# A change to a kernel

A Trainium2 kernel in Tile. Each change is traced through the code before it is run; then its result is given, and at the end why.

## The inputs

From the reference program:

~~~python
D_MODEL = 1024
BATCH = 1
SEQ = 1024
DEPTH = 2
CTX_LEN = 256
GRID_W = 64
HEAD_DIM = 64
ROPE_BASE = 10000.0
EPS = 1e-6
NEG_INF = -1e30
ATTN_SCALE = HEAD_DIM ** -0.5
Q_BLOCK = 128
N_EVEN = (DEPTH + 1) // 2
N_ODD = DEPTH // 2
A_HEADS = 8
A_KV_HEADS = 2
A_GROUP = A_HEADS // A_KV_HEADS
WINDOW = 128
A_WIDTH = A_HEADS * HEAD_DIM
B_HEADS = 4
B_VDIM = 2 * HEAD_DIM
B_WIDTH = B_HEADS * B_VDIM
EVEN_SPLITS = (A_WIDTH, A_KV_HEADS * HEAD_DIM, A_KV_HEADS * HEAD_DIM, A_WIDTH,
               B_HEADS * 2 * HEAD_DIM, B_HEADS * 2 * HEAD_DIM, B_WIDTH, B_WIDTH)
EVEN_IN = sum(EVEN_SPLITS)
G_HEADS = 4
G_DK = (D_MODEL // 2) // G_HEADS
G_DV = D_MODEL // G_HEADS
G_RANK = 16
G_TAU = 16.0
G_CHUNK = 64
ODD_SPLITS = (G_HEADS * G_DK, G_HEADS * G_DK, G_HEADS * G_DV, G_HEADS * G_DV, G_RANK, G_RANK)
ODD_IN = sum(ODD_SPLITS)
kernel_name = 'hybrid_window_diff_gla_prefix_dit'
_drawn_inputs = setup_inputs
def setup_inputs(seed: int = 0) -> dict:
    key = jax.random.key(seed)
    ks = jax.random.split(key, 32)
    f32 = jnp.float32
    def nrm(k, shape, scale):
        return jax.random.normal(k, shape, f32) * scale
    def gain(k, shape):
        return 1.0 + 0.1 * jax.random.normal(k, shape, f32)
    D = D_MODEL
    return {
        'x': nrm(ks[0], (BATCH, SEQ, D), 1.0),
        'c': nrm(ks[1], (BATCH, D), 1.0),
        'ctx': nrm(ks[2], (BATCH, CTX_LEN, D), 1.0),
        'c_ctx': nrm(ks[3], (D,), 1.0),
        'adaln_w': nrm(ks[4], (DEPTH, D, 3 * D), 0.5 * D ** -0.5),
        'adaln_b': nrm(ks[5], (DEPTH, 3 * D), 0.02),
        'norm_g': gain(ks[6], (DEPTH, D)),
        'w_out': nrm(ks[7], (DEPTH, D, D), D ** -0.5),
        'ab_w_in': nrm(ks[8], (N_EVEN, D, EVEN_IN), D ** -0.5),
        'a_q_norm': gain(ks[9], (N_EVEN, HEAD_DIM)),
        'a_k_norm': gain(ks[10], (N_EVEN, HEAD_DIM)),
        'a_sink': nrm(ks[11], (N_EVEN, A_HEADS), 0.5),
        'b_q_norm': gain(ks[12], (N_EVEN, HEAD_DIM)),
        'b_k_norm': gain(ks[13], (N_EVEN, HEAD_DIM)),
        'b_lambda_q1': nrm(ks[14], (N_EVEN, HEAD_DIM), 0.1),
        'b_lambda_k1': nrm(ks[15], (N_EVEN, HEAD_DIM), 0.1),
        'b_lambda_q2': nrm(ks[16], (N_EVEN, HEAD_DIM), 0.1),
        'b_lambda_k2': nrm(ks[17], (N_EVEN, HEAD_DIM), 0.1),
        'b_subln': gain(ks[18], (N_EVEN, B_VDIM)),
        'gla_w_in': nrm(ks[19], (N_ODD, D, ODD_IN), D ** -0.5),
        'gla_wa_f': nrm(ks[20], (N_ODD, G_RANK, G_HEADS * G_DK), G_RANK ** -0.5),
        'gla_ba_f': nrm(ks[21], (N_ODD, G_HEADS * G_DK), 0.1),
        'gla_wa_b': nrm(ks[22], (N_ODD, G_RANK, G_HEADS * G_DK), G_RANK ** -0.5),
        'gla_ba_b': nrm(ks[23], (N_ODD, G_HEADS * G_DK), 0.1),
        'gla_out_norm': gain(ks[24], (N_ODD, G_DV)),
    }
def setup_inputs(seed=0):
    import zlib
    import numpy as np
    out = dict(_drawn_inputs(seed))
    spreads = {}
    factors = {'a_q_norm': 8.0,
     'a_k_norm': 8.0,
     'a_sink': 8.0,
     'b_q_norm': 8.0,
     'b_k_norm': 8.0,
     'b_lambda_q1': 64.0,
     'b_lambda_k1': 8.0,
     'b_lambda_q2': 8.0,
     'b_lambda_k2': 5.396,
     'b_subln': 4.632,
     'gla_ba_f': 8.0,
     'gla_wa_b': 2.781,
     'gla_ba_b': 8.0,
     'gla_out_norm': 2.992}
    for name, (base, spread) in spreads.items():
        noise = np.random.default_rng([zlib.crc32(name.encode()), seed]).standard_normal(out[name].shape)
        drawn = base * np.exp(spread * noise) if base else spread * noise
        out[name] = jnp.asarray(drawn.astype(out[name].dtype))
    for name, factor in factors.items():
        out[name] = (out[name] * factor).astype(out[name].dtype)
    return out
~~~

## The kernel

This version passes the check below. Parts that the changes do not touch are left out, as marked.

~~~python
import math
from contextlib import ExitStack
import numpy as np
import concourse.bass as bass
import concourse.tile as tile
from concourse import mybir
from concourse.masks import make_identity
F32 = mybir.dt.float32
F32R = mybir.dt.float32r
BF16 = mybir.dt.bfloat16
I32 = mybir.dt.int32
AF = mybir.ActivationFunctionType
ALU = mybir.AluOpType
AX = mybir.AxisListType
PSUM = bass.MemoryType.PSUM
P = 128
D = 1024
KB = 8
NT = 10
NX = 8
# ... lines 21 to 24 left out
def f(ap):
    return ap.bitcast(F32)
def drain(g):
    for _ in g:
        pass
# ... lines 30 to 35 left out
def merge(fg, scale, bg):
    owed = 0.0
    for w in fg:
        owed += w * scale
        while owed > 0 and bg is not None:
            c = next(bg, None)
            if c is None:
                bg = None
            else:
                owed -= c
    if bg is not None:
        drain(bg)
class K:
    def __init__(self, tc, es, a):
        self.tc, self.nc, self.es, self.a = tc, tc.nc, es, a
# ... lines 51 to 54 left out
    def pool(self, name, bufs=1, **k):
        return self.es.enter_context(self.tc.tile_pool(name=name, bufs=bufs, **k))
    def st(self, pool, shape, tag, dt=F32, bufs=None):
        k = {} if bufs is None else {"bufs": bufs}
        return pool.tile(shape, dt, tag=tag, name=self.nm(tag), **k)
# ... lines 60 to 62 left out
        self.ps = self.pool("ps", space=PSUM)
# ... lines 64 to 73 left out
    def condition(self, c):
# ... lines 75 to 78 left out
        nc.scalar.activation(th, self.ccol, AF.Tanh, scale=0.5)
        sl = self.st(c, [P, KB, 2], "csl")
        nc.vector.scalar_tensor_tensor(sl, th, 1.0, self.ccol, op0=ALU.add, op1=ALU.mult)
        self.s32 = self.st(c, [P, KB, 16, 2], "s32")
        nc.vector.tensor_scalar(self.s32, sl.unsqueeze(2).to_broadcast([P, KB, 16, 2]), 0.5, None, op0=ALU.mult)
# ... lines 84 to 88 left out
            for j in range(4):
                nc.gpsimd.affine_select(out=self.sel[:, s, :], in_=self.sel[:, s, :], compare_op=ALU.not_equal,
                                        fill=1.0, base=-(32 * j + s), pattern=[[0, P]], channel_multiplier=1)
    def rsqrt(self, out, x):
        self.nc.gpsimd.tensor_tensor(out, x, self.mhalf[: x.shape[0], : x.shape[1]], op=ALU.pow)
# ... lines 94 to 115 stand in the diff
    def adaln_later(self, stage, pool):
# ... lines 117 to 123 stand in the diff
    def adaln_cols(self, layer, rows, n):
        nc, c = self.nc, self.cp
        sh = self.st(c, [P, 2, KB], f"sh{layer}")
        ga = self.st(c, [P, 2, KB], f"ga{layer}")
        for q in range(n // P):
            tp = self.st(self.ps, [P, 4, P], "T", bufs=2)
            nc.tensor.transpose(tp[:, 0, :], rows[:, q * P:(q + 1) * P], self.ident)
            tv = tp[:, 0, :].rearrange("p (j r) -> p j r", r=32)
            for j in range(4):
# ... lines 133 to 135 left out
                elif b < 2 * KB:
                    nc.vector.tensor_scalar(ga[:, :, b - KB], tv[:, j, 0:2], 1.0, self.ng[:, layer, b - KB:b - KB + 1],
                                            op0=ALU.add, op1=ALU.mult)
        return sh, ga
    def adaln_gate(self, rows, c0, n, s, pool, tag):
        nc = self.nc
        g = self.st(pool, [P, D], tag)
        for x in range(0, D, 256):
            col = 2048 + x
            j, o = (col - c0) // n, (col - c0) % n
            pb = self.st(self.ps, [P, 512], "T", bufs=2)
            nc.tensor.matmul(pb[:, 0:256], lhsT=self.sel[32 * j:32 * j + 32, s, :],
                             rhs=rows[32 * j:32 * j + 32, o:o + 256], start=True, stop=True,
                             tile_position=(32 * j, 0))
            nc.scalar.copy(g[:, x:x + 256], pb[:, 0:256])
        return g
    def norm_tile(self, pool, x, xn):
        nc = self.nc
        ss = self.st(pool, [P, 1], "nss", bufs=4)
        nc.scalar.activation(xn, x, AF.Square, accum_out=ss)
# ... lines 156 to 159 left out
        nc.vector.tensor_scalar(xn, x, r, None, op0=ALU.mult)
    def transpose_tile(self, xT, t, xn):
        nc = self.nc
        for h in range(2):
            tp = self.st(self.ps, [P, 4, P], "T", bufs=2)
            for q in range(4):
                k = 4 * h + q
                nc.tensor.transpose(tp[:, q, :], xn[:, k * P:(k + 1) * P], self.ident)
            nc.scalar.copy(xT[:, 4 * h:4 * h + 4, t * P:(t + 1) * P], tp)
    def split_h(self, pool, hp, xT, s, sh, ga):
        nc = self.nc
        for k in range(KB):
            h32 = self.st(pool, [P, 256], "h32", bufs=2)
            nc.vector.tensor_scalar(h32, xT[:, k, :], ga[:, s, k:k + 1], sh[:, s, k:k + 1], op0=ALU.mult, op1=ALU.add)
            nc.scalar.copy(hp[:, 0, k, :], h32)
            nc.vector.tensor_tensor(hp[:, 1, k, :], h32, f(hp[:, 0, k, :]), op=ALU.subtract)
    def mm3(self, ps, lhs, rhs, chunk=0, cost=0):
        nc = self.nc
        n = len(lhs)
        c = 0
        for k in range(n):
            (lh, ll), (rh, rl) = lhs[k], rhs[k]
            for m, (x, y) in enumerate(((lh, rh), (lh, rl), (ll, rh))):
                nc.tensor.matmul(ps, lhsT=x, rhs=y, start=(k == 0 and m == 0), stop=(k == n - 1 and m == 2))
                c += 1
                if chunk and c % chunk == 0:
                    yield chunk * cost
    def mm3a(self, ps, lhs, rhs):
        for _ in self.mm3(ps, lhs, rhs):
            pass
    def split(self, hi, lo, src):
        self.nc.scalar.copy(hi, src)
        self.nc.vector.tensor_tensor(lo, src, f(hi), op=ALU.subtract)
    def layer0(self):
        nc, a, tc = self.nc, self.a, self.tc
        self.hT_d = [tc.dram_tile([P, 2, KB, 256], F32, name=f"hT_d{i}") for i in range(NPAIR)]
# ... lines 196 to 201 stand in the diff
            self.lp = es.enter_context(tc.tile_pool(name="l0b", bufs=1))
            es2 = es.enter_context(ExitStack())
            self.pp = es2.enter_context(tc.tile_pool(name="l0p", bufs=1))
            with ExitStack() as es1:
# ... lines 206 to 213 stand in the diff
                sh, ga = self.adaln_cols(0, rows, 512)
                self.rope_tables(0)
                st = self.l0_state(0)
                get = (self.l0_x, lambda p: self.l0_h(p, sh, ga))
                self.st_w = None
                merge(self.l0_proj(0, st, get), 0.3, self.adaln_later(stage, ap))
            self.ap = es.enter_context(tc.tile_pool(name="l0c", bufs=1, reuse_waits="tile"))
            self.l0_consts()
            for u in range(1, 7):
                if u < 6:
                    st2 = self.l0_state(u)
                    fill = self.l0_proj(u, st2, (None, self.l0_load_h))
                    fc = 55000
                else:
                    st2 = None
                    fill = self.l0_gates()
                    fc = 26000
                att = self.l0_attn_a(u - 1, st) if u < 3 else self.l0_attn_b(u - 3, st)
                merge(att, fc / 10, fill)
                st = st2
        with ExitStack() as es:
            self.op = es.enter_context(tc.tile_pool(name="l0o", bufs=1, reuse_waits="tile"))
            self.l0_out()
    def l0_gains(self):
        nc, a = self.nc, self.a
        gn = self.gain = self.st(self.pp, [P, 8, 64], "gn")
        nc.sync.dma_start(gn, a["gains"].to_broadcast([P, 8 * 64]).rearrange("p (a d) -> p a d", a=8))
        for q in (0, 2):
            nc.vector.tensor_scalar(gn[:, 2 * q:2 * q + 2, :], gn[:, 2 * q:2 * q + 2, :], 0.125, None, op0=ALU.mult)
# ... lines 243 to 290 left out
    def l0_load_h(self, p):
        hp = self.h_tile()
        self.nc.sync.dma_start(f(hp), self.hT_d[p][:])
        return hp
    def l0_x(self, p):
        nc, a, ap = self.nc, self.a, self.ap
        self.xn[p] = []
        for i in (2 * p, 2 * p + 1):
# ... lines 299 to 301 left out
            xn = self.st(ap, [P, D], "xn", bufs=2)
            self.norm_tile(ap, x, xn)
            self.xn[p].append(xn)
    def l0_h(self, p, sh, ga):
        xT = self.st(self.ap, [P, KB, 256], "xT", bufs=1)
        for t in range(2):
            self.transpose_tile(xT, t, self.xn[p][t])
        hp = self.h_tile()
# ... lines 310 to 318 left out
    def l0_proj(self, u, st, get_h):
# ... lines 320 to 324 left out
        nxt = get_h(4)
        rhs = [(x[:, 0, 0:UC], x[:, 1, 0:UC]) for x in w]
        wg = [(x[:, 0, UC:512], x[:, 1, UC:512]) for x in w]
        pend = None
        order = (4, 0, 1, 2, 3)
        for x, p in enumerate(order):
            hp = nxt
            if x < 4:
                if pre:
                    pre(order[x + 1])
                else:
                    nxt = get_h(order[x + 1])
            yield from self.l0_gate(u, p, hp, wg)
            for t in range(2):
# ... lines 339 to 342 left out
                if t == 0 and x < 4 and pre:
                    nxt = get_h(order[x + 1])
                if pend is not None:
                    yield from pend
                pend = self.l0_qkv(famA, i, ps, st)
                next(pend)
        yield from pend
    def l0_gate(self, b, p, hp, wg):
        nc, pp = self.nc, self.pp
        ps = self.st(self.ps, [P, 512], "proj", bufs=2)
# ... lines 353 to 355 left out
        gg = self.st(pp, [P, 5, 64], "qs", bufs=4).rearrange("p a d -> p (a d)")[:, 0:256]
        nc.vector.scalar_tensor_tensor(gg, th, 1.0, ps[:, 0:256], op0=ALU.add, op1=ALU.mult)
        nc.sync.dma_start(self.g_d[:][b * P:(b + 1) * P, p * 256:(p + 1) * 256], gg)
    def l0_gates(self):
        w = [self.load_w(self.a["w_gate"], k, 256) for k in range(KB)]
        for p in range(NPAIR):
            hp = self.l0_load_h(p)
# ... lines 363 to 365 left out
    def l0_qkv(self, famA, i, ps, st):
        nc, pp, lp = self.nc, self.pp, self.lp
# ... lines 368 to 373 left out
        sq = qs()
# ... lines 375 to 382 left out
        xn = qs()
# ... lines 384 to 430 left out
    def l0_attn_a(self, g, st):
        nc, lp, ap = self.nc, self.lp, self.ap
        kk, qs, vs = st["k"], st["q"], st["v"]
        pend = None
        for i in (8, 9, 0, 1, 2, 3, 4, 5, 6, 7):
# ... lines 436 to 440 left out
            for hp in range(2):
                S = self.st(self.ps, [P, 1536], "S")
                pos = []
                for hh in range(2):
                    base = hh * n
                    order = band + [8, 9] if (hh == 1 and nb == 3) else [8, 9] + band
# ... lines 447 to 477 left out
                es = self.st(ap, [P, 2], "aes", bufs=4)
# ... lines 479 to 492 left out
                pend = self.l0_attn_a2(g, i, hp, blocks, pos, hi, lo, wts, vs)
        yield from pend
    def l0_attn_a2(self, g, i, hp, blocks, pos, hi, lo, wts, vs):
        nc, lp, ap = self.nc, self.lp, self.ap
# ... lines 497 to 511 left out
        O = self.st(self.ps, [P, 512], "O")
# ... lines 513 to 524 left out
    def l0_attn_b(self, h, st):
        nc, lp, ap = self.nc, self.lp, self.ap
        kk, qs, vs = st["k"], st["q"], st["v"]
        pend = None
        post = []
        for p in (4, 0, 1, 2, 3):
# ... lines 531 to 533 left out
            pair = dict(p=p, h=h, kc0=kc0, n=n, nb=nb, wts=[], z1=[], vs=vs)
            for t in range(2):
# ... lines 536 to 538 left out
                for s in range(2):
                    S = self.st(self.ps, [P, 1536], "S")
                    rows = slice(64 * s, 64 * s + 64)
# ... lines 542 to 570 left out
                pend = self.l0_attn_b2(pair, t, hi, lo, post)
        yield from pend
        for x in post:
            yield from x
    def l0_attn_b2(self, pair, t, hi, lo, post):
        nc, lp, ap = self.nc, self.lp, self.ap
        nb, wts, vs = pair["nb"], pair["wts"], pair["vs"]
        for j in range(nb // 2):
            if t == 0:
                wts.append(self.st(ap, [P, 2, 2, 256], "wt", F32R, bufs=5))
            tp = self.st(self.ps, [P, 4, P], "T", F32R, bufs=2)
            for b in range(2):
                for x, src in enumerate((hi, lo)):
                    nc.tensor.transpose(tp[:, 2 * b + x, :], src[:, (2 * j + b) * P:(2 * j + b + 1) * P], self.identr)
            (nc.vector.tensor_copy if j % 3 == 2 else nc.scalar.copy)(
                wts[j][:, :, :, t * P:(t + 1) * P], f(tp).rearrange("p (b x) q -> p b x q", b=2))
            yield 0.08
        if t == 0:
            return
        O = self.st(self.ps, [P, 512], "O")
        Ov = O[:, 0:256]
        for b in range(nb):
            v = vs[pair["kc0"] // P + b]
# ... lines 594 to 597 left out
            if b % 2:
                yield 0.03
        sc = self.st(ap, [P, 512], "sc", bufs=2)
        o32, sq = sc[:, 0:256], sc[:, 256:512]
# ... lines 602 to 612 stand in the diff
        for t in range(2):
            nc.vector.scalar_tensor_tensor(rs[:, t:t + 1], sp[:, t:t + 1], 1.0 / 128, pair["z1"][t], op0=ALU.mult,
# ... lines 615 to 624 stand in the diff
                             stop=True)
        y = dg[:, 256:512]
        nc.vector.scalar_tensor_tensor(y, o32, self.subln, bp[:, 0:256], op0=ALU.mult, op1=ALU.mult)
        nc.sync.dma_start(self.oT_d[:][512 + h * P:512 + (h + 1) * P, p * 256:(p + 1) * 256], y)
        yield 0
    def load_wout(self, layer, pool):
        out = []
        for k in range(KB):
            raw = self.st(pool, [P, D], "woraw", bufs=2)
            self.nc.sync.dma_start(raw, self.a["w_out"][layer, k * P:(k + 1) * P, :])
            w = self.st(pool, [P, 2, D], "wo", F32R, bufs=KB)
            self.split(w[:, 0, :], w[:, 1, :], raw)
            out.append(w)
        return out
    def out_tile(self, wo, hl, gt, res, dst):
        nc = self.nc
        for h in range(2):
            ps = self.st(self.ps, [P, 512], "proj", bufs=2)
            sl = slice(512 * h, 512 * h + 512)
            self.mm3a(ps, [(hl[:, 0, k, :], hl[:, 1, k, :]) for k in range(KB)], [(x[:, 0, sl], x[:, 1, sl]) for x in wo])
            nc.vector.tensor_tensor(dst[:, sl], ps, gt[:, sl], op=ALU.mult)
            nc.vector.tensor_tensor(dst[:, sl], dst[:, sl], res[:, sl], op=ALU.add)
    def l0_out(self):
        nc, a = self.nc, self.a
        op = self.op
        wo = self.load_wout(0, op)
        self.h1_d = [self.tc.dram_tile([P, 2, KB, 256], F32, name=f"h1_d{i}") for i in range(NPAIR)]
        rows0 = self.st(op, [P, 256], "ar")
# ... lines 653 to 659 stand in the diff
                i = 2 * p + t
                cols = slice(i * P, (i + 1) * P)
                o = self.st(op, [P, KB, P], "oo", bufs=2)
                nc.sync.dma_start(o, self.oT_d[:][:, cols].rearrange("(b p) q -> p b q", p=P))
                g = self.st(op, [P, KB, P], "og", bufs=2)
                nc.sync.dma_start(g, self.g_d[:][:, cols].rearrange("(b p) q -> p b q", p=P))
                x = self.st(op, [P, D], "xin", bufs=2)
                src = a["x"][i * P:(i + 1) * P, :] if i < NX else a["ctx"][(i - NX) * P:(i - NX + 1) * P, :]
                nc.sync.dma_start(x, src)
                nc.vector.scalar_tensor_tensor(o, o, 0.5, g, op0=ALU.mult, op1=ALU.mult)
                hl = self.st(op, [P, 2, KB, P], "ohl", F32R, bufs=2)
                self.split(hl[:, 0], hl[:, 1], o)
                x1 = self.st(op, [P, D], "x1", bufs=2)
                self.out_tile(wo, hl, gts[0 if i < NX else 1], x, x1)
                if i < NX:
# ... lines 675 to 783 stand in the diff
        nc.sync.dma_start(self.onb, self.a["onorm"].to_broadcast([P, 256]))
        self.tri = []
        one = self.st(lp, [P, P], "kmt", bufs=3)
        nc.gpsimd.memset(one, 1.0)
        for s in (1, -1):
            m = self.st(lp, [P, P], f"tri{s}", I32)
            nc.gpsimd.affine_select(out=m, in_=one, compare_op=ALU.is_ge, fill=0.0, base=0, pattern=[[s, P]],
                                    channel_multiplier=-s)
            self.tri.append(m)
        self.abuf = []
        for i in range(2):
            t = self.st(lp, [P, 2, P], f"abuf{i}")
            nc.gpsimd.memset(t, 0.0)
            self.abuf.append(t)
    def load_w1(self, src, k, ncols):
        nc, lp = self.nc, self.lp
        raw = self.st(lp, [P, ncols], "wraw", bufs=2)
        nc.sync.dma_start(raw, src[:, k, :])
        w = self.st(lp, [P, 2, ncols], "w", F32R, bufs=9)
# ... lines 803 to 823 stand in the diff
                    nc.scalar.copy(kT[:, cols], ps[:, 0:256])
            for t in range(2):
                i = 2 * p + t
# ... lines 827 to 848 stand in the diff
            nc.vector.tensor_tensor(q, qT, e[:, 0:NX * P], op=ALU.mult)
            e2 = self.st(lp, [P, NT * P], "E", bufs=1)
            nc.scalar.activation(e2, Dt, AF.Exp, scale=-1.0 / 16)
            k = self.st(lp, [P, NT * P], f"km{d}")
# ... lines 853 to 858 stand in the diff
        for x in range(NT - 1):
            for d in range(2):
                n = orders[d][x]
                nx = orders[d][x + 1]
                tp = self.st(self.ps, [P, 512], "T", bufs=2)
                nc.tensor.transpose(tp[:, 0:P], km[d][:, n * P:(n + 1) * P], self.ident)
                kt = self.st(lp, [P, P], "kmt", bufs=3)
                nc.scalar.copy(kt, tp[:, 0:P])
                ds = self.st(self.ps, [P, 1536], "S")
                nc.tensor.matmul(ds[:, 0:256], lhsT=kt, rhs=vs[n], start=True, stop=True)
                u = self.st(lp, [P, 256], f"U{d}", bufs=2)
# ... lines 870 to 882 stand in the diff
            av = aps[:, 0:256].rearrange("p (d t) -> p d t", d=2)
            for d in range(2):
                nc.tensor.matmul(av[:, d, :], lhsT=km[d][:, bl], rhs=qm[d][:, bl], start=True, stop=True)
            ab = self.abuf[n % 2]
            for d in range(2):
                nc.vector.copy_predicated(ab[:, d, :], self.tri[d], av[:, d, :])
            at = self.st(lp, [P, P], "at", bufs=2)
            nc.vector.tensor_tensor(at, ab[:, 0, :], ab[:, 1, :], op=ALU.add)
            O = self.st(self.ps, [P, 512], "O")
            Ov = O[:, 0:256]
            nc.tensor.matmul(Ov, lhsT=qm[0][:, bl], rhs=T[0][n], start=True, stop=False)
            nc.tensor.matmul(Ov, lhsT=qm[1][:, bl], rhs=T[1][n], start=False, stop=False)
            nc.tensor.matmul(Ov, lhsT=at, rhs=vs[n], start=False, stop=True)
            sq = self.st(lp, [P, 256], "osq", bufs=1)
            ss = self.st(lp, [P, 1], "oss", bufs=4)
            nc.scalar.activation(sq, Ov, AF.Square, accum_out=ss)
            ms = self.st(lp, [P, 1], "oms", bufs=4)
            nc.vector.tensor_scalar(ms, ss, 1.0 / 256, EPS, op0=ALU.mult, op1=ALU.add)
            r = self.st(lp, [P, 1], "orr", bufs=4)
            self.rsqrt(r, ms)
            y = self.st(lp, [P, 256], "oy", bufs=2)
# ... lines 904 to 909 stand in the diff
        rows1 = self.st(op, [P, 768], "ar1")
        nc.sync.dma_start(rows1, self.r1_d[:])
        self.make_sel(op)
        gt = self.adaln_gate(rows1, 0, 768, 0, op, "gt")
        for i in range(NX):
            y = self.st(op, [P, D], "yin", bufs=2)
            nc.sync.dma_start(y, self.y_d[:][i * P:(i + 1) * P, :])
            x = self.st(op, [P, D], "xin", bufs=2)
            nc.sync.dma_start(x, self.x1_d[:][i * P:(i + 1) * P, :])
            hl = self.st(op, [P, 2, KB, P], "ohl", F32R, bufs=2)
            for hh in range(2):
                tp = self.st(self.ps, [P, 4, P], "T", bufs=2)
# ... lines 922 to 925 left out
                nc.scalar.copy(hl[:, 0, sl, :], tp)
                nc.vector.tensor_tensor(hl[:, 1, sl, :], tp, f(hl[:, 0, sl, :]), op=ALU.subtract)
            o = self.st(op, [P, D], "fo", bufs=2)
            self.out_tile(wo, hl, gt, x, o)
            nc.sync.dma_start(a["out"][i * P:(i + 1) * P, :], o)
def _head_perm():
    r = np.arange(16)
    return np.concatenate([r, 32 + r, 16 + r, 48 + r])
def layout(inputs):
    g = {k: np.asarray(v) for k, v in inputs.items()}
    hp = _head_perm()
# ... lines 937 to 950 left out
    def ph(m):
        n = m.shape[1] // 64
        return m.reshape(D, n, 64)[:, :, hp].reshape(D, n * 64)
    gates = np.concatenate([ga, gb], 1)
    units = []
    for u in range(2):
        units.append(kt(np.concatenate([ph(qa[:, 256 * u:256 * u + 256]), ph(ka[:, 64 * u:64 * u + 64]),
                                        va[:, 64 * u:64 * u + 64], gates[:, P * u:P * u + P]], 1)))
    for h in range(4):
        s = slice(128 * h, 128 * h + 128)
        units.append(kt(np.concatenate([ph(qb[:, s]), ph(kb[:, s]), vb[:, s], gates[:, P * (h + 2):P * (h + 3)]], 1)))
    o["w_unit"] = np.ascontiguousarray(np.stack(units))
    o["w_gate"] = np.ascontiguousarray(kt(gates[:, 6 * P:]))
    sw = np.concatenate([np.arange(32, 64), np.arange(32)])
    gl = []
    for nme in ("a_q_norm", "a_k_norm", "b_q_norm", "b_k_norm"):
        v = g[nme][0][hp]
        gl += [v, v[sw]]
    o["gains"] = np.ascontiguousarray(np.stack(gl).reshape(1, 512))
    o["lam"] = np.ascontiguousarray(np.concatenate(
        [g["b_lambda_q1"][0], g["b_lambda_k1"][0], g["b_lambda_q2"][0], g["b_lambda_k2"][0]]).reshape(1, 256))
    o["sink"] = np.ascontiguousarray(g["a_sink"].reshape(1, 8))
    o["subln"] = np.ascontiguousarray(g["b_subln"].reshape(128, 1))
    w = g["gla_w_in"][0]
    wq, wk, wv, wg, wr = w[:, :512], w[:, 512:1024], w[:, 1024:2048], w[:, 2048:3072], w[:, 3072:]
    o["w_head"] = np.ascontiguousarray(np.stack([kt(np.concatenate(
        [wq[:, 128 * h:128 * h + 128], wk[:, 128 * h:128 * h + 128], wv[:, 256 * h:256 * h + 256],
         wg[:, 256 * h:256 * h + 256]], 1)) for h in range(4)]))
# ... lines 979 to 986 stand in the diff
    ar = (pos // 64).astype(np.float32)[:, None] * inv[None]
    ac = (pos % 64).astype(np.float32)[:, None] * inv[None]
    cos = np.concatenate([np.cos(ar), np.cos(ac)] * 2, 1)
    sin = np.concatenate([-np.sin(ar), -np.sin(ac), np.sin(ar), np.sin(ac)], 1)
    o["rope"] = np.ascontiguousarray(
        np.stack([cos, sin]).astype(np.float32).reshape(2, NX, P, 64).transpose(2, 0, 1, 3))
    return o
def build(nc, aps):
    with tile.TileContext(nc, schedule_with_timeline_sim=True) as tc:
# ... lines 996 to 1003 stand in the diff
    import concourse.bacc as _bacc
    from concourse.bass_utils import run_bass_kernel_spmd as _run
    nc = _bacc.Bacc("TRN2", target_bir_lowering=False, num_devices=1)
    ins = layout(inputs)
# ... lines 1008 to 1010 left out
    aps["out"] = nc.dram_tensor("out", (D, D), F32, kind="ExternalOutput").ap()
    build(nc, aps)
    r = _run(nc, [arrays], core_ids=[0])
    return r.results[0]["out"].reshape(1, D, D)
~~~

## The check

Each version is built for the chip and then run in the instruction-level simulator with its race detector on. The run must end, and the outputs must be finite and agree with the reference within bounds. A version can fail by a data race, a semaphore race, a deadlock, NaN or inf, wrong values, a read of memory that it has not written, or a refusal by the build. The simulator fills memory that was never written with NaN and refuses most reads of bytes that still belong to an earlier tile. Tile gives a tile its slot at its first write; tiles of one tag take their slots in the order in which the code first writes them, while other ready work may be reordered; a deadlock over slots is found when the kernel is built.

## Change 1, to the kernel above

~~~diff
--- before.py
+++ after.py
@@ -94,22 +94,24 @@
     def adaln_rows(self, layer, c0, n, stage, per, psum, out_pool, tag):
         nc, a = self.nc, self.a
         ps = psum()
-        br = stage(n)
+        br = self.st(out_pool, [P, n], "arb")
         for j in range(4):
             nc.sync.dma_start(br[32 * j:32 * j + 32, :],
                               a["adaln_b"][layer:layer + 1, c0 + n * j:c0 + n * (j + 1)].to_broadcast([32, n]))
         for k in range(KB):
+            yield 860 * n / 512
+            w = {}
             for j0 in range(0, 4, per):
-                yield 215 * per * n / 512
-                w = stage(per * n)
-                nc.sync.dma_start(w, a["adaln_w"][layer, k * P:(k + 1) * P, c0 + n * j0:c0 + n * (j0 + per)])
-                for j in range(j0, j0 + per):
-                    for x in range(0, n, 512):
-                        e = min(n, x + 512)
-                        nc.tensor.matmul(ps[32 * j:32 * j + 32, x:e],
-                                         lhsT=self.s32[:, k, :, :].rearrange("p a b -> p (a b)"),
-                                         rhs=w[:, n * (j - j0) + x:n * (j - j0) + e], start=(k == 0),
-                                         stop=(k == KB - 1), tile_position=(0, 32 * j))
+                t = stage(per * n)
+                nc.sync.dma_start(t, a["adaln_w"][layer, k * P:(k + 1) * P, c0 + n * j0:c0 + n * (j0 + per)])
+                for j in range(per):
+                    w[j0 + j] = t[:, n * j:n * j + n]
+            for x in range(0, n, 512):
+                e = min(n, x + 512)
+                for j in range(4):
+                    nc.tensor.matmul(ps[32 * j:32 * j + 32, x:e],
+                                     lhsT=self.s32[:, k, :, :].rearrange("p a b -> p (a b)"), rhs=w[j][:, x:e],
+                                     start=(k == 0), stop=(k == KB - 1), tile_position=(0, 32 * j))
         rows = self.st(out_pool, [P, n], tag)
         nc.vector.tensor_tensor(rows, ps[:, 0:n], br, op=ALU.add)
         return rows
@@ -117,7 +119,7 @@
         psum = lambda: self.st(self.ps, [P, 1536], "S")
         rows = yield from self.adaln_rows(0, 2048, 256, stage, 4, psum, pool, "ar")
         self.nc.sync.dma_start(self.r0_d[:], rows)
-        rows = yield from self.adaln_rows(1, 0, 768, stage, 2, psum, pool, "ar1")
+        rows = yield from self.adaln_rows(1, 0, 768, stage, 1, psum, pool, "ar1")
         self.nc.sync.dma_start(self.r1_d[:], rows)
         self.sh1, self.ga1 = self.adaln_cols(1, rows, 768)
         yield 1300
@@ -196,6 +198,11 @@
         self.oT_d = tc.dram_tile([D, NT * P], F32, name="oT_d")
         self.g_d = tc.dram_tile([D, NT * P], F32, name="g_d")
         self.x1_d = tc.dram_tile([D, D], F32, name="x1_d")
+        self.D_d = tc.dram_tile([P, 8, NT * P], F32, name="D_d")
+        self.y_d = tc.dram_tile([D, D], F32, name="y_d")
+        self.tot = self.st(self.cp, [P, 8, NT], "tot")
+        self.mid = self.st(self.cp, [P, 8, NT], "mid")
+        self.alpha = self.st(self.cp, [P, 8, NT], "alpha")
         self.r0_d = tc.dram_tile([P, 256], F32, name="r0_d")
         self.r1_d = tc.dram_tile([P, 768], F32, name="r1_d")
         with ExitStack() as es:
@@ -206,8 +213,8 @@
                 ap = self.ap = es1.enter_context(tc.tile_pool(name="l0a", bufs=1))
                 self.condition(ap)
                 self.l0_gains()
-                stage = lambda n: self.st(ap, [P, 2048], "aw", bufs=2)[:, 0:n]
-                g = self.adaln_rows(0, 0, 512, stage, 4, lambda: self.st(self.ps, [P, 512], "O"), ap, "ar")
+                stage = lambda n: self.st(ap, [P, 1024], "aw", bufs=4)[:, 0:n]
+                g = self.adaln_rows(0, 0, 512, stage, 2, lambda: self.st(self.ps, [P, 512], "O"), ap, "ar")
                 rows = ret(g)
                 self.xn = {}
                 self.l0_x(4)
@@ -602,11 +609,11 @@
         nc.scalar.copy(o32, Ov)
         nc.scalar.activation(sq, Ov, AF.Square)
         rr = self.st(ap, [P, 2], "brr", bufs=2)
-        post.append(self.b_post1(pair, sq, rr))
-        post.append(self.b_post2(pair, o32, rr))
-    def b_post1(self, pair, sq, rr):
+        post.append(self.b_post1(pair, O, sq, rr))
+        post.append(self.b_post2(pair, O, o32, rr))
+    def b_post1(self, pair, O, sq, rr):
         nc, ap = self.nc, self.ap
-        sp = self.st(self.ps, [P, 512], "T", bufs=2)
+        sp = O[:, 256:258]
         for t in range(2):
             nc.tensor.matmul(sp[:, t:t + 1], lhsT=sq[:, t * P:(t + 1) * P], rhs=self.ones[:, 0:1], start=True, stop=True)
         rs = self.st(ap, [P, 2], "brs", bufs=2)
@@ -615,10 +622,10 @@
                                            op1=ALU.add)
         self.rsqrt(rr, rs)
         yield 0
-    def b_post2(self, pair, o32, rr):
+    def b_post2(self, pair, O, o32, rr):
         nc, ap, p, h = self.nc, self.ap, pair["p"], pair["h"]
         dg = self.st(ap, [P, 512], "sc2", bufs=1)
-        bp = self.st(self.ps, [P, 512], "T", bufs=2)
+        bp = O
         for t in range(2):
             nc.vector.tensor_scalar(dg[:, t * P:(t + 1) * P], self.ident, rr[:, t:t + 1], None, op0=ALU.mult)
             nc.tensor.matmul(bp[:, t * P:(t + 1) * P], lhsT=self.ones, rhs=dg[:, t * P:(t + 1) * P], start=True,
@@ -653,7 +660,16 @@
         nc.sync.dma_start(rows0, self.r0_d[:])
         self.make_sel(op)
         gts = [self.adaln_gate(rows0, 2048, 256, s, op, f"gt{s}") for s in range(2)]
-        pend = []
+        self.decay_consts(op)
+        pend, dec = [], []
+        def step():
+            for g in list(dec):
+                if next(g, None) is None:
+                    dec.remove(g)
+            xT, t, xn, p = pend.pop(0)
+            hp = self.l0_next(op, xT, t, xn, p)
+            if hp is not None:
+                dec.append(self.decay(op, p, hp))
         for p in (4, 0, 1, 2, 3):
             xT = self.st(op, [P, KB, 256], "xT", bufs=1)
             for t in range(2):
@@ -675,109 +691,109 @@
                     nc.sync.dma_start(self.x1_d[:][i * P:(i + 1) * P, :], x1)
                 xn = self.st(op, [P, D], "xn", bufs=1)
                 self.norm_tile(op, x1, xn)
-                if pend:
-                    pend.pop(0)()
-                pend.append(lambda xT=xT, t=t, xn=xn, p=p: self.l0_next(op, xT, t, xn, p))
+                pend.append((xT, t, xn, p))
+                while len(pend) > 1:
+                    step()
         while pend:
-            pend.pop(0)()
+            step()
+        for g in dec:
+            drain(g)
+        self.decay_alpha(op)
     def l0_next(self, op, xT, t, xn, p):
         self.transpose_tile(xT, t, xn)
         if t == 1:
             hp = self.st(op, [P, 2, KB, 256], "hp", F32R, bufs=1)
             self.split_h(op, hp, xT, 0 if p < 4 else 1, self.sh1, self.ga1)
             self.nc.sync.dma_start(self.h1_d[p][:], f(hp))
+            return hp
+    def decay_consts(self, op):
+        nc, a = self.nc, self.a
+        wr = self.st(op, [P, KB, 64], "wr")
+        nc.gpsimd.memset(wr, 0.0)
+        nc.sync.dma_start(wr.rearrange("p k (a c) -> p k a c", a=2)[:, :, :, 0:16],
+                          a["w_r"].rearrange("p k (a c) -> p k a c", a=2))
+        self.wrs = self.st(op, [P, 2, KB, 64], "wrs", F32R)
+        self.split(self.wrs[:, 0], self.wrs[:, 1], wr)
+        wa = self.wa = self.st(op, [64, 512], "wa")
+        nc.sync.dma_start(wa[0:16, :], a["wa_f"])
+        nc.sync.dma_start(wa[16:17, :], a["ba"][0:1, :])
+        nc.sync.dma_start(wa[32:48, :], a["wa_b"])
+        nc.sync.dma_start(wa[48:49, :], a["ba"][1:2, :])
+        self.smask = self.st(op, [P, 2048], "smask", BF16)
+        nc.gpsimd.memset(self.smask, 1.0)
+        nc.gpsimd.memset(self.smask.rearrange("p (n t) -> p n t", t=P)[:, :, 0:1], 0.0)
+    def decay(self, op, p, hp):
+        nc = self.nc
+        ps = self.st(self.ps, [P, 512], "O")
+        self.mm3a(ps[0:64, 0:256], [(self.wrs[:, 0, k, :], self.wrs[:, 1, k, :]) for k in range(KB)],
+                  [(hp[:, 0, k, :], hp[:, 1, k, :]) for k in range(KB)])
+        rT = self.st(op, [64, 256], "rT", bufs=1)
+        nc.gpsimd.memset(rT, 1.0)
+        for r in (0, 32):
+            nc.scalar.copy(rT[r:r + 16, :], ps[r:r + 16, 0:256])
+        yield 1
+        if p == 4:
+            self.tc.keep_in_program_order(nc.scalar.preload_act_table_set("natural_log_exp_and_others"))
+        za = self.st(self.ps, [P, 1536], "S")
+        zb = self.st(self.ps, [P, 512], "O")
+        for hd in range(8):
+            r = 32 * (hd // 4)
+            z = za[:, 256 * hd:256 * hd + 256] if hd < 6 else zb[:, 256 * hd - 1536:256 * hd - 1280]
+            nc.tensor.matmul(z, lhsT=self.wa[r:r + 17, (hd % 4) * P:(hd % 4 + 1) * P], rhs=rT[r:r + 17, :],
+                             start=True, stop=True)
+        ab = self.st(op, [P, 2048], "zab", bufs=1)
+        la = self.st(op, [P, 2048], "zla", bufs=1)
+        for z, c0, c1 in ((za, 0, 1536), (zb, 1536, 2048)):
+            nc.scalar.activation(ab[:, c0:c1], z, AF.Abs)
+            nc.vector.tensor_scalar(la[:, c0:c1], z, 0.0, None, op0=ALU.min)
+        nc.scalar.activation(ab, ab, AF.Exp, scale=-1.0)
+        nc.scalar.activation(ab, ab, AF.Ln, bias=1.0)
+        nc.gpsimd.tensor_tensor(la, la, ab, op=ALU.subtract)
+        B = self.st(op, [P, 2048], "zab", bufs=1)
+        nc.vector.tensor_tensor_scan(B, self.smask, la, 0.0, op0=ALU.mult, op1=ALU.add)
+        B4 = B.rearrange("p (e n t) -> p e n t", e=8, n=2)
+        nc.vector.tensor_copy(self.tot[:, :, 2 * p:2 * p + 2], B4[:, :, :, P - 1])
+        Bd = B[:, 1024:2048]
+        nc.gpsimd.tensor_tensor(Bd, la[:, 1024:2048], Bd, op=ALU.subtract)
+        nc.vector.tensor_copy(self.mid[:, :, 2 * p:2 * p + 2], B4[:, :, :, 63])
+        for e in range(8):
+            nc.vector.tensor_tensor(B4[:, e], B4[:, e],
+                                    self.mid[:, e, 2 * p:2 * p + 2].unsqueeze(2).to_broadcast([P, 2, P]), op=ALU.subtract)
+        nc.sync.dma_start(self.D_d[:][:, :, 256 * p:256 * p + 256], B.rearrange("p (e t) -> p e t", e=8))
+    def decay_alpha(self, op):
+        nc = self.nc
+        for h in range(4):
+            tf, mf = self.tot[:, h, :], self.mid[:, h, :]
+            tb, mb = self.tot[:, 4 + h, :], self.mid[:, 4 + h, :]
+            af = self.alpha[:, h, :]
+            nc.vector.tensor_tensor(af, tf, mf, op=ALU.subtract)
+            nc.vector.tensor_tensor(af[:, 0:7], af[:, 0:7], mf[:, 1:8], op=ALU.add)
+            nc.vector.tensor_tensor(af[:, 8:9], af[:, 8:9], mf[:, 9:10], op=ALU.add)
+            nc.vector.tensor_tensor(af[:, 9:10], af[:, 9:10], mf[:, 0:1], op=ALU.add)
+            ab2 = self.alpha[:, 4 + h, :]
+            t2 = self.st(op, [P, NT], "t2", bufs=2)
+            nc.vector.tensor_tensor(t2, tb, mb, op=ALU.add)
+            nc.vector.tensor_tensor(ab2[:, 1:10], t2[:, 0:9], mb[:, 1:10], op=ALU.subtract)
+            nc.vector.memset(ab2[:, 0:1], 0.0)
+        fl = self.alpha.rearrange("p e n -> p (e n)")
+        nc.scalar.activation(fl, fl, AF.Exp, scale=1.0 / 16)
     def get_h1(self, pool, p, bufs=2):
         hp = self.st(pool, [P, 2, KB, 256], "h", F32R, bufs=bufs)
         self.nc.sync.dma_start(f(hp), self.h1_d[p][:])
         return hp
     def layer1(self):
-        nc, a, tc = self.nc, self.a, self.tc
-        self.D_d = [[tc.dram_tile([P, NT * P], F32, name=f"D_d{h}{d}") for d in range(2)] for h in range(4)]
-        self.y_d = tc.dram_tile([D, D], F32, name="y_d")
         with ExitStack() as es:
-            self.gp = es.enter_context(tc.tile_pool(name="l1c", bufs=1, reuse_waits="tile"))
-            with ExitStack() as es2:
-                self.rp = es2.enter_context(tc.tile_pool(name="l1r", bufs=1, reuse_waits="tile"))
-                self.l1_decay()
-            with ExitStack() as es2:
-                self.lp = es2.enter_context(tc.tile_pool(name="l1g", bufs=1, reuse_waits="tile"))
-                self.l1_consts()
-                for h in range(4):
-                    self.l1_head(h)
+            self.lp = es.enter_context(self.tc.tile_pool(name="l1g", bufs=1, reuse_waits="tile"))
+            self.l1_consts()
+            st = {}
+            drain(self.l1_proj(0, st))
+            for h in range(1, 5):
+                st2 = {}
+                merge(self.gla(h - 1, st), 70000 / 26, self.l1_proj(h, st2) if h < 4 else None)
+                st = st2
         with ExitStack() as es:
-            self.op = es.enter_context(tc.tile_pool(name="l1o", bufs=1, reuse_waits="tile"))
+            self.op = es.enter_context(self.tc.tile_pool(name="l1o", bufs=1, reuse_waits="tile"))
             self.l1_out()
-    def l1_decay(self):
-        nc, a = self.nc, self.a
-        rp, gp = self.rp, self.gp
-        wr = self.st(rp, [P, KB, 64], "wr")
-        nc.vector.memset(wr, 0.0)
-        nc.sync.dma_start(wr.rearrange("p k (a c) -> p k a c", a=2)[:, :, :, 0:16],
-                          a["w_r"].rearrange("p k (a c) -> p k a c", a=2))
-        wrs = self.st(rp, [P, 2, KB, 64], "wrs", F32R)
-        nc.scalar.copy(wrs[:, 0], wr)
-        nc.vector.tensor_tensor(wrs[:, 1], wr, f(wrs[:, 0]), op=ALU.subtract)
-        wa = self.st(rp, [64, 512], "wa")
-        nc.sync.dma_start(wa[0:16, :], a["wa_f"])
-        nc.sync.dma_start(wa[32:48, :], a["wa_b"])
-        ba = self.st(rp, [P, 2, 4], "ba")
-        nc.sync.dma_start(ba, a["ba"])
-        msk = self.st(rp, [P, NT * P], "smask")
-        nc.gpsimd.memset(msk, 1.0)
-        nc.gpsimd.memset(msk.rearrange("p (n t) -> p n t", t=P)[:, :, 0:1], 0.0)
-        rT = self.st(rp, [64, NT * P], "rT")
-        for p in (4, 0, 1, 2, 3):
-            hp = self.get_h1(rp, p)
-            ps = self.st(self.ps, [P, 512], "proj", bufs=2)
-            self.mm3a(ps[0:64, 0:256], [(wrs[:, 0, k, :], wrs[:, 1, k, :]) for k in range(KB)],
-                     [(hp[:, 0, k, :], hp[:, 1, k, :]) for k in range(KB)])
-            nc.scalar.copy(rT[:, 256 * p:256 * p + 256], ps[0:64, 0:256])
-        nc.scalar.preload_act_table_set("natural_log_exp_and_others")
-        self.mid = self.st(gp, [P, 4, 2, NT], "mid")
-        self.tot = self.st(gp, [P, 4, 2, NT], "tot")
-        for h in range(4):
-            for d in range(2):
-                ab = self.st(rp, [P, NT * P], "zab", bufs=2)
-                mn = self.st(rp, [P, NT * P], "zmn", bufs=2)
-                for c0 in range(0, NT * P, 512):
-                    c1 = min(c0 + 512, NT * P)
-                    z = self.st(self.ps, [P, 512], "O" if (c0 // 512) % 2 else "T", bufs=1 if (c0 // 512) % 2 else 2)
-                    zz = z[:, 0:c1 - c0]
-                    nc.tensor.matmul(zz, lhsT=wa[32 * d:32 * d + 16, h * P:(h + 1) * P],
-                                     rhs=rT[32 * d:32 * d + 16, c0:c1], start=True, stop=True)
-                    nc.scalar.activation(ab[:, c0:c1], zz, AF.Abs, bias=ba[:, d, h:h + 1])
-                    nc.vector.tensor_scalar(mn[:, c0:c1], zz, ba[:, d, h:h + 1], 0.0, op0=ALU.add, op1=ALU.min)
-                nc.scalar.activation(ab, ab, AF.Exp, scale=-1.0)
-                nc.scalar.activation(ab, ab, AF.Ln, bias=1.0)
-                la = self.st(rp, [P, NT * P], "zla", bufs=2)
-                nc.gpsimd.tensor_tensor(la, mn, ab, op=ALU.subtract)
-                B = self.st(rp, [P, NT * P], "zB", bufs=2)
-                nc.vector.tensor_tensor_scan(B, msk, la, 0.0, op0=ALU.mult, op1=ALU.add)
-                Bv = B.rearrange("p (n t) -> p n t", t=P)
-                nc.scalar.copy(self.tot[:, h, d, :], Bv[:, :, P - 1])
-                if d == 1:
-                    nc.gpsimd.tensor_tensor(B, la, B, op=ALU.subtract)
-                nc.scalar.copy(self.mid[:, h, d, :], Bv[:, :, 63])
-                Dt = self.st(rp, [P, NT * P], "zD", bufs=2)
-                nc.vector.tensor_tensor(Dt.rearrange("p (n t) -> p n t", t=P), Bv,
-                                        self.mid[:, h, d, :].unsqueeze(2).to_broadcast([P, NT, P]), op=ALU.subtract)
-                nc.sync.dma_start(self.D_d[h][d][:], Dt)
-        self.alpha = self.st(gp, [P, 4, 2, NT], "alpha")
-        for h in range(4):
-            tf, mf = self.tot[:, h, 0, :], self.mid[:, h, 0, :]
-            tb, mb = self.tot[:, h, 1, :], self.mid[:, h, 1, :]
-            af = self.alpha[:, h, 0, :]
-            nc.vector.tensor_tensor(af, tf, mf, op=ALU.subtract)
-            nc.vector.tensor_tensor(af[:, 0:7], af[:, 0:7], mf[:, 1:8], op=ALU.add)
-            nc.vector.tensor_tensor(af[:, 8:9], af[:, 8:9], mf[:, 9:10], op=ALU.add)
-            nc.vector.tensor_tensor(af[:, 9:10], af[:, 9:10], mf[:, 0:1], op=ALU.add)
-            ab2 = self.alpha[:, h, 1, :]
-            t2 = self.st(rp, [P, NT], "t2", bufs=2)
-            nc.vector.tensor_tensor(t2, tb, mb, op=ALU.add)
-            nc.vector.tensor_tensor(ab2[:, 1:10], t2[:, 0:9], mb[:, 1:10], op=ALU.subtract)
-            nc.vector.memset(ab2[:, 0:1], 0.0)
-        nc.scalar.activation(self.alpha.rearrange("p h d n -> p (h d n)"), self.alpha.rearrange("p h d n -> p (h d n)"),
-                             AF.Exp, scale=1.0 / 16)
     def l1_consts(self):
         nc, lp = self.nc, self.lp
         self.onb = self.st(lp, [P, 256], "onb")
@@ -803,21 +819,26 @@
         nc.scalar.copy(w[:, 0], raw)
         nc.vector.tensor_tensor(w[:, 1], raw, f(w[:, 0]), op=ALU.subtract)
         return w
-    def l1_head(self, h):
+    def l1_proj(self, h, st):
         nc, lp = self.nc, self.lp
         w = [self.load_w1(self.a["w_head"][h], k, 768) for k in range(KB)]
-        qT = self.st(lp, [P, NX * P], "qT")
-        kT = self.st(lp, [P, NT * P], "kT")
-        vs, gs = [None] * NT, [None] * NX
-        for p in (4, 0, 1, 2, 3):
-            hp = self.get_h1(lp, p)
+        qT = st["q"] = self.st(lp, [P, NX * P], "qT")
+        kT = st["k"] = self.st(lp, [P, NT * P], "kT")
+        vs, gs = st["v"], st["g"] = [None] * NT, [None] * NX
+        order = (4, 0, 1, 2, 3)
+        nxt = self.get_h1(lp, 4)
+        for x, p in enumerate(order):
+            hp = nxt
+            if x < 4:
+                nxt = self.get_h1(lp, order[x + 1])
             hr = [(hp[:, 0, k, :], hp[:, 1, k, :]) for k in range(KB)]
             cols = slice(256 * p, 256 * p + 256)
             for b in range(2):
                 if b == 0 and p == 4:
                     continue
                 ps = self.st(self.ps, [P, 512], "proj", bufs=2)
-                self.mm3a(ps[:, 0:256], [(x[:, 0, b * P:b * P + P], x[:, 1, b * P:b * P + P]) for x in w], hr)
+                yield from self.mm3(ps[:, 0:256], [(y[:, 0, b * P:b * P + P], y[:, 1, b * P:b * P + P]) for y in w], hr,
+                                    6, 109)
                 if b == 0:
                     nc.scalar.mul(qT[:, cols], ps[:, 0:256], 128 ** -0.5)
                 else:
@@ -827,22 +848,22 @@
                 n = 512 if i < NX else 256
                 ps = self.st(self.ps, [P, 512], "proj", bufs=2)
                 tl = slice(t * P, t * P + P)
-                self.mm3a(ps[:, 0:n], [(hp[:, 0, k, tl], hp[:, 1, k, tl]) for k in range(KB)],
-                         [(x[:, 0, 256:256 + n], x[:, 1, 256:256 + n]) for x in w])
-                vs[i] = self.st(lp, [P, 256], "v", bufs=12)
+                yield from self.mm3(ps[:, 0:n], [(hp[:, 0, k, tl], hp[:, 1, k, tl]) for k in range(KB)],
+                                    [(y[:, 0, 256:256 + n], y[:, 1, 256:256 + n]) for y in w], 3, 0.42 * n)
+                vs[i] = self.st(lp, [P, 256], "v", bufs=16)
                 nc.scalar.copy(vs[i], ps[:, 0:256])
                 if i < NX:
                     th = self.st(lp, [P, 256], "gth", bufs=1)
                     nc.scalar.activation(th, ps[:, 256:512], AF.Tanh, scale=0.5)
-                    gs[i] = self.st(lp, [P, 256], "gg", bufs=9)
+                    gs[i] = self.st(lp, [P, 256], "gg", bufs=12)
                     nc.vector.scalar_tensor_tensor(gs[i], th, 1.0, ps[:, 256:512], op0=ALU.add, op1=ALU.mult)
-        self.gla(h, qT, kT, vs, gs)
-    def gla(self, h, qT, kT, vs, gs):
+    def gla(self, h, st):
         nc, lp = self.nc, self.lp
+        qT, kT, vs, gs = st["q"], st["k"], st["v"], st["g"]
         qm, km = [], []
         for d in range(2):
             Dt = self.st(lp, [P, NT * P], "D", bufs=1)
-            nc.sync.dma_start(Dt, self.D_d[h][d][:])
+            nc.sync.dma_start(Dt, self.D_d[:][:, 4 * d + h, :])
             e = self.st(lp, [P, NT * P], "E", bufs=1)
             nc.scalar.activation(e[:, 0:NX * P], Dt[:, 0:NX * P], AF.Exp, scale=1.0 / 16)
             q = self.st(lp, [P, NX * P], f"qm{d}")
@@ -853,6 +874,7 @@
             nc.vector.tensor_tensor(k, kT, e2, op=ALU.mult)
             qm.append(q)
             km.append(k)
+            yield 0
         orders = [[8, 9] + list(range(8)), [9, 8] + list(range(7, -1, -1))]
         T = [{}, {}]
         U = [None, None]
@@ -870,13 +892,14 @@
                 if U[d] is None:
                     nc.vector.tensor_copy(u, ds[:, 0:256])
                 else:
-                    al = self.alpha[:, h, d, orders[d][x - 1]:orders[d][x - 1] + 1]
+                    al = self.alpha[:, 4 * d + h, orders[d][x - 1]:orders[d][x - 1] + 1]
                     nc.vector.scalar_tensor_tensor(u, U[d], al, ds[:, 0:256], op0=ALU.mult, op1=ALU.add)
                 U[d] = u
                 if nx < NX:
                     t = self.st(lp, [P, 256], f"Ts{d}", bufs=8)
-                    nc.gpsimd.tensor_scalar(t, u, self.alpha[:, h, d, n:n + 1], 0.0, op0=ALU.mult, op1=ALU.add)
+                    nc.gpsimd.tensor_scalar(t, u, self.alpha[:, 4 * d + h, n:n + 1], 0.0, op0=ALU.mult, op1=ALU.add)
                     T[d][nx] = t
+                yield 1
         for n in range(NX):
             bl = slice(n * P, (n + 1) * P)
             aps = self.st(self.ps, [P, 512], "T", bufs=2)
@@ -904,6 +927,7 @@
             nc.vector.scalar_tensor_tensor(y, Ov, r, self.onb, op0=ALU.mult, op1=ALU.mult)
             nc.vector.scalar_tensor_tensor(y, y, 0.5, gs[n], op0=ALU.mult, op1=ALU.mult)
             nc.sync.dma_start(self.y_d[:][bl, 256 * h:256 * h + 256], y)
+            yield 1
     def l1_out(self):
         nc, a, op = self.nc, self.a, self.op
         wo = self.load_wout(1, op)
@@ -979,8 +1003,7 @@
     o["w_r"] = np.ascontiguousarray(kt(wr))
     o["wa_f"] = np.ascontiguousarray(g["gla_wa_f"][0])
     o["wa_b"] = np.ascontiguousarray(g["gla_wa_b"][0])
-    ba = np.stack([g["gla_ba_f"][0], g["gla_ba_b"][0]])
-    o["ba"] = np.ascontiguousarray(ba.reshape(2, 4, P).transpose(2, 0, 1))
+    o["ba"] = np.ascontiguousarray(np.stack([g["gla_ba_f"][0], g["gla_ba_b"][0]]))
     o["onorm"] = np.ascontiguousarray(g["gla_out_norm"].reshape(1, 256))
     pos = np.arange(D)
     inv = (np.float32(10000.0) ** (-np.arange(16, dtype=np.float32) / np.float32(16))).astype(np.float32)
@@ -996,8 +1019,7 @@
         with ExitStack() as es:
             k = K(tc, es, aps)
             k.constants()
-            with tc.manual_schedule(engines={mybir.EngineType.PE}):
-                k.layer0()
+            k.layer0()
             k.layer1()
     return k
 def kernel(**inputs):
~~~

### Trace

1. Hunks, in order.
- `adaln_rows`: `br` moves to tag "arb"; all staged "aw" tiles of one k are loaded before that k's matmuls.
- `adaln_later`: layer 1 uses per=1.
- `layer0`: `D_d`, `y_d`, `tot`, `mid`, `alpha` are created early.
- `stage`: [P,1024], bufs=4; the first call uses per=2.
- `b_post1`, `b_post2`: results go into the "O" tile instead of "T" tiles.
- `l0_out`: a `step()` queue; new `decay_consts`, `decay`, `decay_alpha`; `l1_decay` is removed.
- `layer1`, `l1_proj`, `gla`: generators joined by `merge`; "v" bufs 16, "gg" bufs 12; new indices 4*d+h.
- `layout`: `ba` becomes [2,512].
- `build`: the `manual_schedule` on PE is removed.

2. "aw" slots. Call 1: n=512, per=2, two tiles of 1024 columns per k. Call 2: n=256, per=4, one tile of 1024. Call 3: n=768, per=1, four tiles per k, against bufs=4. All four fit at once, and k+1's loads wait on k's matmuls, which need only "S". No cycle forms. "arb" has one slot, sized to 768, and each `br` is freed by its own `tensor_tensor(rows, ...)`. The four j groups write partitions 32j:32j+32, different quadrants, so `start=(k == 0)` of one does not clear another; x=0 and x=512 are different banks.

3. Does "O" in `b_post1/2` make a slot cycle? "O" has one slot. `post` generators run later; the lines that pop `post` inside the pair loop are left out. At t=1 the next pair allocates a new "O" tile. Its first matmul waits for the release of the old one, which now includes the post matmuls and `scalar_tensor_tensor(y, o32, self.subln, bp[:, 0:256], ...)`. Those need `sq`, `o32`, `rr`, `dg`, not the new O. With `manual_schedule` gone the PE order is free, so the posts can go first. Data: `sp = O[:, 256:258]` is disjoint from `Ov`; `bp[:, 0:256]` overwrites `Ov` after `nc.scalar.copy(o32, Ov)` and the Square have read it, a tracked WAR in one tile. Every matmul of the two posts has start=True, stop=True, and `Ov` has been read before them, so cleared bits do no harm.

4. `step()` order. Tile (p=4,t=0) is appended, no step. (4,1): step pops (4,0). (0,0): step pops (4,1), returns `hp`, appends decay(4). (0,1): `next` runs decay(4) part 1. (1,0): `next` runs part 2 and ends, then `l0_next(0,1)` writes the new `hp`. So the `hp` reads (part 1) precede the next `hp` write. For the last pair p=3, `drain(g)` runs both parts. "xn" bufs=1 and "xT" bufs=1: the new `xn` is written in code before the old is transposed, as in the passing code; the old transpose needs only a "T" slot and its own xT, whose predecessor is read by `split_h` earlier in code. It closes there.

5. "O" in `decay`. Part 1 `ps` is released by the two `nc.scalar.copy(rT[r:r + 16, :], ...)`; `zb` follows in part 2 and needs rT, consistent. `rT` is memset to 1.0 over 64 partitions, then rows 0:16 and 32:48 are overwritten; rows 16 and 48 stay 1.0. `wa[r:r + 17]` covers rows 0..16 and 32..48, all written by the four DMAs; `a["ba"][0:1, :]` is [1,512]. "zab": `ab` is last read by `nc.gpsimd.tensor_tensor(la, la, ab, ...)`, and `B` is first written by the scan that reads `la`. One slot suffices.

6. The z matmuls and banks. `za` is [P,1536] fp32, three banks of 512 columns:
- hd 0,1: columns 0:512, bank 0, r=0
- hd 2,3: 512:1024, bank 1, r=0
- hd 4,5: 1024:1536, bank 2, r=32
- hd 6,7: `zb[:, 0:256]`, `zb[:, 256:512]`, r=32.
Do two row tiles write one bank? The Trainium skill, page "PSUM — Partial Sum Buffer", states that different row tiles may not use the same bank at once. No bank mixes r=0 and r=32 within `za`. `zb` reuses the slot of part 1's `ps`, separated by release. ScalarE Abs and VectorE min read the same tile, and Tile serializes same-bank pairs of two engines. No collision follows.

7. Values. la = min(z,0) - ln(1+exp(-|z|)), bias included through the ones row. The layout is e = hd = 4d+h, columns 256e. `smask` is zero at every 128th column, so the scan restarts per chunk. `tot` is copied before `Bd = B[:, 1024:2048]` is replaced (e 4..7, d=1), `mid` after, as before. `D_d[:, :, 256p:256p+256]` and the reads `4 * d + h` agree. All five p write columns 2p:2p+2, so `tot` and `mid` are full before `decay_alpha`.

8. `layer1` merge. `gla` yields 0, 0, then 1. With w=0, `owed` stays 0, so both d blocks, the only readers of `qT` and `kT`, are traced before `l1_proj(h)` starts. The single slots "qT", "kT" are then free.

9. "v" slots: 10 tiles per head, bufs=16. Head h-1 holds 10 tiles, head h gets 6 (i=8,9,0,1,2,3) and its 7th (i=4) needs a release. vs[8], vs[9] of h-1 are released in the recurrence at x=1; the others in the output loop. The 7th and 8th take those two; the 9th (i=6) needs vs[0] read in output step n=0. "gg": 8 per head, bufs=12; the 5th new tile (i=4) needs gs[0], read at n=0. Do `gla`'s steps depend on `l1_proj(h)`? They use "T", "S", "O"; the projection uses "proj", "w", "h". No tag is shared except "v" and "gg", where gla only reads. Trace order: each yield grants 2692; pair 4 costs 2616+2×2580=7776, other pairs 5232+2×5161=15554. i=4 is in p=2, its `gs` write after about 7776+31108+5232+5161=49277, that is yield 19. Yields 1..18 are the recurrence and yield 19 follows n=0. So gs[0] is read in code just before. i=5 at 54438, yield 21; i=6 at 64831, yield 25. Even program order is safe.

10. Space. "l0o": wo 64 KiB, woraw 8, oo/og/xin/x1 32, ohl 16, xT 8, xn 4, hp 16, gt 8, h32 2, ar 1, sel 1: 160 KiB. Added: wr 2, wrs 4, wa 2, smask 4, rT 1, zab 8, zla 8: 29, total 189 plus the constant pool, whose lines are left out. "l1g": w 54, wraw 6, h 32, qT/kT 9, v 16, gg 12, D/E 10, qm/km 18, Ts 16, U 4, small about 10: 187 KiB. Both stay under about 208. "l0a": aw 16 KiB as before, plus 3 KiB for "arb".

11. Legality. DMA destinations at partitions 16 and 48 are DMA, not engine, operands. The gpsimd ops touch SBUF only. The scan's two SBUF inputs both start at partition 0; on a bf16 mask beside fp32 data the Trainium skill does not say. `keep_in_program_order` is a new name whose definition is not printed.

12. Weighing. No printed line leads to a fault. The riskiest new accesses are the row-tiled z matmuls, closed by `256 * hd` with `r = 32 * (hd // 4)`, and the held "O" slot, eased by removing `manual_schedule`; same-tag first-write order with the unprinted `post` pops remains the open risk, a deadlock. The forecast is a pass.

Verdict before the run: it passes the check (chance of passing: 62 in 100).

### Result

The version passed the check.

## Why change 1 passed

A near version failed with a data race:

~~~text
PsumBankConflict: PSUM bank conflict (core 0): PE WRITE(S_2861_12589) and the earlier PE WRITE(S_2861_12589) both use PSUM bank 5, partitions 0-31, and nothing orders them: the earlier instruction is PE instruction #6307 and engine PE is only synchronized with PE instructions through #6250. PSUM collision: two Tensor Engine matmuls from different row tiles (stationary operands at SBUF partitions 0 and 32, tiling mode 32x128) write the same PSUM bank quadrant (partitions 0-127 and 0-127) without ordering. The PE array runs different row tiles of one tiling mode concurrently; on trn2 this is NRT error 1004 (PSUM_COLLISION) at 4 or more fp32 columns per matmul and silently wrong sums at 1-2 col [cut]
~~~

From that version to this one (the hunks that bear on the fault; 4 others are left out):

~~~diff
--- before.py
+++ after.py
@@ -738,7 +738,7 @@
         zb = self.st(self.ps, [P, 512], "O")
         for hd in range(8):
-            r = 32 * (hd % 2)
+            r = 32 * (hd // 4)
             z = za[:, 256 * hd:256 * hd + 256] if hd < 6 else zb[:, 256 * hd - 1536:256 * hd - 1280]
-            nc.tensor.matmul(z, lhsT=self.wa[r:r + 17, (hd // 2) * P:(hd // 2 + 1) * P], rhs=rT[r:r + 17, :],
+            nc.tensor.matmul(z, lhsT=self.wa[r:r + 17, (hd % 4) * P:(hd % 4 + 1) * P], rhs=rT[r:r + 17, :],
                              start=True, stop=True)
         ab = self.st(op, [P, 2048], "zab", bufs=1)
~~~

The new `decay` could most easily have broken at its z matmuls. They use two row tiles, with stationary `self.wa[r:r + 17, ...]` at partition 0 or 32, and each writes a 256-column slice, of `za` for hd 0 to 5 and of `zb` for hd 6 and 7. A bank holds 512 fp32 columns, so hd 0/1, 2/3 and 4/5 share the banks of `za`, and 6/7 share `zb`.

The deciding rule is that two TensorE writes from different row tiles of one tiling mode must not share a bank and 32-partition quadrant without ordering. The Trainium skill, page "PSUM — Partial Sum Buffer", states it, and the message agrees with it.

The line `r = 32 * (hd // 4)` keeps the change right. It gives r=0 for hd 0 to 3 and r=32 for hd 4 to 7, and that switch falls at column 1024, a bank edge. No bank mixes row tiles.

The near version had `r = 32 * (hd % 2)`, which puts r=0 and r=32 in every bank. Its message names two PE writes to one "S" tile in bank 5, with stationary operands at partitions 0 and 32 and tiling 32x128. That likely points to a neighbouring hd pair in `za`. The removed `l1_decay` gave each z matmul its own PSUM tile. A run on the chip: not run.

The trace in hindsight. Step 6 decided it, by mapping hd pairs to banks against `r = 32 * (hd // 4)`.

Steps recounted, both of which hold:
- Step 9, "`gs` write after about 7776+31108+5232+5161=49277": that write follows the resumption past the group's last yield. This needs a total credit above 49277; 18×70000/26=48462 falls short, so yield 19 stands.
- Step 10, "160 KiB": the listed items add to 64+8+32+16+8+4+16+8+2+1+1=160, and the sum holds.

One sentence is false: step 9's "No tag is shared except "v" and "gg"". `gla` also reads "qT" and "kT", which `l1_proj` writes; step 8 had already shown that those slots are free by then, so the conclusion stands.

The result settles, for the check, the deadlock doubt over the held "O" slot, the space totals, the bf16 mask in the scan and `keep_in_program_order`. Step 3 rested on the left-out `post` pops, and step 10 on the unprinted constant pool.

To carry over. When a change packs matmuls of one tiling mode whose stationary operands start at different partitions into slices of one PSUM tile, map each slice to its 512-column fp32 bank and check that no bank quadrant receives writes from two row tiles without ordering.
